# A change to a kernel

A Trainium2 kernel in Tile. Each change is traced through the code before it is run; then its result is given, and at the end why.

## The inputs

From the reference program:

~~~python
D_MODEL = 1024
BATCH = 1
SEQ = 256
DEPTH = 1
HEAD_DIM = 64
N_HEADS_DIL = 8
N_HEADS_MOBA = 8
N_HEADS_SELF = N_HEADS_DIL + N_HEADS_MOBA
DIL_WIDTH = N_HEADS_DIL * HEAD_DIM
MOBA_WIDTH = N_HEADS_MOBA * HEAD_DIM
MIX_WIDTH = DIL_WIDTH + MOBA_WIDTH
DILATION_PAIRS = ((128, 1), (512, 4), (2048, 16))
MOBA_BLOCK = 256
MOBA_TOPK = 3
MOBA_QCHUNK = 16
N_BUCKETS = 32
MAX_DISTANCE = 2048
N_MEM = 256
N_HEADS_MEM = 4
HEAD_DIM_MEM = D_MODEL // N_HEADS_MEM
D_FF = 2816
CONV_WIDTH = 3
EPS = 1e-6
NEG_INF = -1e30
DEPTH_2 = 2
GRID_W = 64
CTX_LEN = 256
N_Q_HEADS = 8
N_KV_HEADS = 2
GQA_GROUP = N_Q_HEADS // N_KV_HEADS
HEAD_DIM_2 = 128
ATTN_WIDTH = N_Q_HEADS * HEAD_DIM_2
KV_WIDTH = N_KV_HEADS * HEAD_DIM_2
ROPE_THETA = 10000.0
ROPE_FREQS = HEAD_DIM_2 // 4
Q_BLOCK = 128
ATTN_SCALE = 1.0 / math.sqrt(HEAD_DIM_2)
GMLP_WIDTH = D_MODEL
GMLP_GROUPS = 4
GMLP_GROUP_DIM = GMLP_WIDTH // GMLP_GROUPS
CHUNK = 128
CONV_WIDTH_2 = D_MODEL
CONV_KERNEL = 31
N_BRANCHES = 3
def setup_inputs(seed=0):
    out = dict(first_inputs(seed))
    for name, value in second_inputs(seed + 1).items():
        if name != "x":
            out[name + "_2"] = value
    return out
def setup_inputs(seed=0):
    import zlib
    import numpy as np
    out = dict(_drawn_inputs(seed))
    spreads = {}
    factors = {'g_out_dil': 4.975,
     'g_out_moba': 4.935,
     'g_cross': 8.0,
     'g_mem': 8.0,
     'g_ffn': 4.575,
     'conv_b': 6.783,
     'ctx_2': 2.95,
     'q_norm_g_2': 8.0,
     'k_norm_g_2': 8.0,
     'conv_b_2': 7.782,
     'conv_norm_b_2': 8.0}
    for name, (base, spread) in spreads.items():
        noise = np.random.default_rng([zlib.crc32(name.encode()), seed]).standard_normal(out[name].shape)
        drawn = base * np.exp(spread * noise) if base else spread * noise
        out[name] = __import__('jax').numpy.asarray(drawn.astype(out[name].dtype))
    for name, factor in factors.items():
        out[name] = (out[name] * factor).astype(out[name].dtype)
    return out
~~~

## The kernel

This version passes the check below. Parts that the changes do not touch are left out, as marked.

~~~python
import math
from contextlib import ExitStack
import numpy as np
import concourse.bass as bass
import concourse.tile as tile
from concourse import mybir
F32 = mybir.dt.float32
F32R = mybir.dt.float32r
AF = mybir.ActivationFunctionType
OP = mybir.AluOpType
AX = mybir.AxisListType
P = 128
T = 256
D = 1024
KD = D // P
EPS = 1e-6
NEG = -1e30
D_FF = 2816
NFF = D_FF // P
NREL = 383
TAPS = 31
PAD = 15
# ... lines 23 to 43 left out
    qa, ka, va, qb, kb, vb = (wi[:, i * 512 : (i + 1) * 512] for i in range(6))
# ... lines 45 to 73 left out
VEC = {}
# ... lines 75 to 108 left out
    add = np.zeros((16, NREL + 1), np.float32)
# ... lines 110 to 118 left out
def _fm(x):
    return np.ascontiguousarray(x.reshape(T, KD, P).transpose(2, 1, 0)).reshape(P, KD * T)
# ... lines 121 to 127 left out
    ada = a["ada_w_2"]
# ... lines 129 to 137 left out
    def __init__(self, tiles, joint):
        self.tiles, self.joint = tiles, joint
    def at(self, k, s=1):
        return self.tiles[k][:, s, :] if self.joint else self.tiles[k // 2][:, k % 2, :]
    def f32(self, k, s=1):
        return self.at(k, s).bitcast(F32)
class Build:
    def __init__(self, tc, ctx, aps):
        self.tc, self.nc = tc, tc.nc
        self.a = aps
        pool = lambda name, bufs, space=None: ctx.enter_context(
            tc.tile_pool(name=name, bufs=bufs, **({"space": space} if space else {})))
        self.cp = pool("consts", 1)
        self.tp = pool("temps", 10)
        self.st = pool("stats", 2)
        self.sm = pool("small", 8)
        self.xp = pool("bridge", 1)
        self.pm = pool("pmm", 5, bass.MemoryType.PSUM)
        self.px = pool("paux", 2, bass.MemoryType.PSUM)
        self.pada = pool("pada", 1, bass.MemoryType.PSUM)
        self.dp = pool("scratch", 1, bass.MemoryType.DRAM)
        self.ph = None
        self.ci = 0
# ... lines 161 to 163 left out
    def phase(self, slots, panels, raw, whole):
        if self.ph:
            self.ph.close()
        self.ph = ExitStack()
        pool = lambda name, bufs: self.ph.enter_context(
            self.tc.tile_pool(name=self.name(name), bufs=bufs, reuse_waits="tile"))
        self.sp, self.wp, self.rp, self.whole = pool("slots", slots), pool("panels", panels), pool("raw", raw), whole
    def low(self, n=100000):
        return self.tc.high_priority(offset=-n)
    def name(self, s):
        self.uid += 1
        return f"{self.stage}_{s}{self.uid}"
    def slot(self, dt=F32):
        return self.sp.tile([P, 2, T], dt, name=self.name("s"), tag="s")
    def temp(self):
        return self.tp.tile([P, 2, T], F32, name=self.name("t"), tag="t")
    def tiny(self, n):
        return self.sm.tile([P, n], F32, name=self.name("y"), tag=f"y{n}")
    def psum(self):
        return self.pm.tile([P, 2, T], F32, name=self.name("pm"), tag="pm")
    def patt(self):
        return self.psum().rearrange("p s t -> p (s t)")
    def paux(self):
        return self.px.tile([P, 512], F32, name=self.name("px"), tag="px")
    def act(self, n, joint, dt=F32):
        return Act([self.slot(dt) for _ in range(n if joint else n // 2)], joint)
    def vec(self, name, k=0, n=1):
        o = VEC[name] + k
        return self.vecs[:, o : o + n]
    def panels(self, nk=KD):
        nc = self.nc
        raws = []
        if self.whole:
            raw = self.rp.tile([P, 2048], F32, name=self.name("raw"), tag="raw")
            nc.sync.dma_start(raw, self.a["ws"][self.ci])
            raws = [raw[:, :1024], raw[:, 1024:]]
        else:
            for h in range(2):
                raw = self.rp.tile([P, 1024], F32, name=self.name("raw"), tag="raw")
# ... lines 203 to 207 left out
        for raw in raws:
            wh = self.wp.tile([P, 1024], F32R, name=self.name("wh"), tag="wh")
            wl = self.wp.tile([P, 1024], F32R, name=self.name("wl"), tag="wl")
# ... lines 211 to 213 left out
        return out
    def mm(self, ps, panel, act, s=1, k0=0, nk=KD, first=True, last=True):
        hi, lo = act
        wh, wl = panel
        for k in range(nk):
            a, b = wh[:, k * P : (k + 1) * P], wl[:, k * P : (k + 1) * P]
            x, y = hi.at(k0 + k, s), lo.at(k0 + k, s)
            self.nc.tensor.matmul(ps, a, x, start=first and k == 0, stop=False)
            self.nc.tensor.matmul(ps, a, y, start=False, stop=False)
            self.nc.tensor.matmul(ps, b, x, start=False, stop=last and k == nk - 1)
    def mm_tok(self, ps, panels, width, act, s, tt):
        hi, lo = act
        per = 1024 // width
        for k in range(KD):
# ... lines 228 to 233 left out
            self.nc.tensor.matmul(ps, x, wl[:, c], start=False, stop=k == KD - 1)
    def split(self, hi, lo, src, scale=None):
        nc = self.nc
        if scale is None:
            nc.scalar.copy(hi, src)
            nc.vector.tensor_tensor(lo, src, hi.bitcast(F32), OP.subtract)
        else:
            nc.scalar.activation(hi, src, AF.Copy, scale=scale)
            nc.vector.scalar_tensor_tensor(lo, src, scale, hi.bitcast(F32), OP.mult, OP.subtract)
    def stt(self, out, a, s, b, op0=OP.mult, op1=OP.mult):
        self.nc.vector.scalar_tensor_tensor(out, a, s, b, op0, op1)
    def add(self, out, a, b):
        self.nc.gpsimd.tensor_tensor(out, a, b, OP.add)
    def acc(self):
        return {"t": None, "n": 0, "last": None}
    def acc_add(self, acc, ap):
        if acc["last"] is not None:
            if acc["t"] is None:
                acc["t"] = acc["last"]
            else:
                if acc["n"] == 1:
                    t = self.st.tile([P, 2, T], F32, name=self.name("acc"), tag="acc", bufs=3)
                else:
                    t = acc["t"]
                self.add(t, acc["t"], acc["last"])
                acc["t"] = t
            acc["n"] += 1
        acc["last"] = ap
    def acc_sq(self, acc, src):
        t = self.temp()
        self.nc.scalar.activation(t, src, AF.Square)
        self.acc_add(acc, t)
    def acc_views(self, acc, joint, s):
        ts = [t for t in (acc["t"], acc["last"]) if t is not None]
        return [t[:, s, :] for t in ts] if joint else [t[:, h, :] for t in ts for h in range(2)]
    def total(self, views):
        ps = self.paux()[:, :T]
        for i, v in enumerate(views):
            self.nc.tensor.matmul(ps, self.ones, v, start=i == 0, stop=i == len(views) - 1)
        return ps
    def rstd(self, ps, n):
        r = self.st.tile([P, T], F32, name=self.name("rstd"), tag="rstd", bufs=4)
        self.nc.scalar.activation(r, ps, AF.Sqrt, bias=self.eps, scale=1.0 / n)
        self.nc.vector.reciprocal(r, r)
        return r
    def norm_stat(self, acc, n, joint=False, s=1):
        return self.rstd(self.total(self.acc_views(acc, joint, s)), n)
    def gain(self, src, nk, rstd, g, k0=0, dst=None):
        hi, lo = dst or (self.act(nk, False, F32R), self.act(nk, False, F32R))
        for u in range(nk // 2):
            t = self.temp()
            for j in range(2):
                k = 2 * u + j
                self.stt(t[:, j, :], src.at(k), self.vec(g, k), rstd)
            v = k0 // 2 + u
            self.split(hi.tiles[v], lo.tiles[v], t)
        return hi, lo
    def setup(self):
        nc, cp, a = self.nc, self.cp, self.a
        self.vecs = cp.tile([P, VEC["_n"]], F32, name="vecs")
        nc.gpsimd.dma_start(self.vecs, a["vec"])
        cst = cp.tile([P, 2 * P + 2 * T], F32, name="cst")
        nc.gpsimd.dma_start(cst, a["cst"])
        self.ident, self.flip = cst[:, :P], cst[:, P : 2 * P]
        self.cos, self.sin = cst[:, 2 * P : 2 * P + T], cst[:, 2 * P + T :]
        self.ones = cp.tile([P, P], F32, name="ones")
        nc.gpsimd.memset(self.ones, 1.0)
        self.eps = cp.tile([P, 1], F32, name="eps")
        nc.gpsimd.memset(self.eps, EPS)
        self.mods = []
    def load_act(self, src):
        into = self.act(KD, False)
        v = src.rearrange("p (u j t) -> p u j t", u=KD // 2, j=2)
        for u in range(KD // 2):
            self.nc.scalar.dma_start(into.tiles[u], v[:, u])
        return into
    def ada_setup(self):
        nc = self.nc
        c = self.vec("c", 0, 2 * KD)
        th = self.tiny(2 * KD)
        nc.scalar.activation(th, c, AF.Tanh, scale=0.5)
        self.sc = self.cp.tile([P, 2 * KD], F32, name="silu_c")
        self.stt(self.sc, th, 1.0, c, OP.add, OP.mult)
        nc.vector.tensor_scalar(self.sc, self.sc, 0.5, None, OP.mult)
    def ada_part(self, l, n):
        nc = self.nc
        if len(self.mods) <= l:
            self.mods.append(self.cp.tile([P, 48, 2], F32, name=f"mods{l}"))
            self.ada_at = 0
        c0 = self.ada_at
        n = min(n, 48 - c0)
        self.ada_at += n
        ps = self.paux()[:, : 2 * n].rearrange("p (c s) -> p c s", s=2)
        for c in range(c0, c0 + n):
            for h in range(2):
                raw = self.slot().rearrange("p s (a c) -> p (s a) c", a=2)
                o = (c % 2) * 1024 + h * 512
                nc.sync.dma_start(raw, self.a["ada"][l * 24 + c // 2][:, o : o + 512].rearrange("p (k c) -> p k c", k=4))
                for k in range(4):
                    kk = 4 * h + k
                    nc.tensor.matmul(ps[:, c - c0, :], raw[:, k, :], self.sc[:, 2 * kk : 2 * kk + 2],
                                     start=kk == 0, stop=kk == KD - 1)
        nc.vector.tensor_tensor(self.mods[l][:, c0 : c0 + n, :], ps,
                                self.vec(f"ada_b{l}", c0, n)[:, :, None].to_broadcast([P, n, 2]), OP.add)
    def ada_finish(self, l, part):
        name = {1: "mix_pre_g", 2: "mix_post_g", 4: "ffn_pre_g", 5: "ffn_post_g"}[part]
        b = self.vec(f"{name}{l}", 0, KD)[:, :, None].to_broadcast([P, KD, 2])
        m = self.mods[l][:, 8 * part : 8 * part + 8, :]
        if part in (1, 4):
            self.stt(m, m, 1.0, b, OP.add, OP.mult)
        else:
            self.nc.vector.tensor_tensor(m, m, b, OP.mult)
    def mod(self, l, part, k, s):
        return self.mods[l][:, part * 8 + k, s : s + 1]
    def pipe(self, gens, fill=iter(())):
        live, gens = [], list(gens)
        while gens or live:
            next(fill, None)
            if gens:
                live.insert(0, gens.pop(0))
            live = [g for g in live if next(g, self) is not self]
    def bias_tables(self):
        nc, a = self.nc, self.a
        rel = self.cp.tile([32, 16], F32, name="rel")
        nc.scalar.dma_start(rel, a["relT"])
        oh = self.temp().rearrange("p s t -> p (s t)")[:32, : NREL + 1]
        nc.scalar.dma_start(oh, a["onehot"])
        ad = self.temp().rearrange("p s t -> p (s t)")[:16, : NREL + 1]
        nc.scalar.dma_start(ad, a["addc"])
        ps = self.paux()
        nc.tensor.matmul(ps[:16, : NREL + 1], rel, oh, start=True, stop=True)
        row = self.temp().rearrange("p s t -> p (s t)")[:16, : NREL + 1]
        nc.vector.tensor_tensor(row, ps[:16, : NREL + 1], ad, OP.add)
        scr = self.dp.tile([16, NREL + 1], F32, name="relrow")
        nc.sync.dma_start(scr, row)
        self.tb = [self.slot() for _ in range(8)]
        for i in range(8):
            t = self.temp()
            nc.sync.dma_start(t, bass.AP(tensor=scr.tensor, offset=scr.offset + 2 * i * (NREL + 1),
                                         ap=[[1, P], [NREL + 1, 2], [1, T]]))
            ps = self.paux().rearrange("p (s t) -> p s t", s=2)
            nc.tensor.matmul(ps, self.flip, t, start=True, stop=True)
            nc.vector.tensor_copy(self.tb[i], ps)
    def qkv_first(self, u, qk, v):
        nc = self.nc
        for i in range(4):
            p = self.panels()
            ps = self.psum()
            for j in range(2):
                self.mm(ps[:, j, :], p[j], u)
            t = self.slot()
            nc.scalar.copy(t, ps)
            qk.append(t)
            yield
        p = self.panels() + self.panels()
        for tt in range(2):
            ps = self.patt()
            self.mm_tok(ps, p, 512, u, 1, tt)
            t = self.slot().rearrange("p s t -> p (s t)")
            nc.scalar.copy(t, ps)
            v.append(t)
            yield
# ... lines 396 to 401 left out
        ps = self.patt()
# ... lines 403 to 432 left out
    def attn_first(self, half, qk, v, fill):
        y, acc, po = Act([self.slot(), self.slot()], False), self.acc(), {}
        self.pipe([self.head_first(half, h, qk, v, y, acc, po) for h in range(8)], fill)
        return y, acc
    def mem_stat(self):
        m, acc = self.load_act(self.a["memT"]), self.acc()
# ... lines 439 to 441 left out
    def mem_proj(self, km, vm):
        nc = self.nc
        mh = self.mem_stat()
        for i in range(4):
            p = self.panels()
            ps = self.psum()
            for j in range(2):
                self.mm(ps[:, j, :], p[j], mh)
            t = self.slot()
            nc.scalar.copy(t, ps)
            km.tiles.append(t)
            yield
        for hf in range(2):
            p = self.panels() + self.panels()
            for tt in range(2):
                ps = self.patt()
                self.mm_tok(ps, p, 512, mh, 1, tt)
                t = self.slot().rearrange("p s t -> p (s t)")
                nc.scalar.copy(t, ps)
                vm.append(t)
                yield
    def head_mem(self, h, u, rb, km, vm, o):
        nc = self.nc
        p = self.panels()
        ps = self.psum()
        for j in range(2):
            self.mm(ps[:, j, :], p[j], u)
        q = self.slot()
        nc.vector.tensor_tensor(q, ps, rb, OP.mult)
        yield
        ps = self.psum()
        for qt in range(2):
            for dk in range(2):
                nc.tensor.matmul(ps[:, qt, :], q[:, dk, qt * P : (qt + 1) * P], km.at(2 * h + dk),
                                 start=dk == 0, stop=dk == 1)
        s, sm = self.softmax_1(ps, 2, None, 1.0 / 16)
        yield
        pt = self.softmax_2(s, sm, 2)[0]
        yield
        po = self.psum()
        for dk in range(2):
            for kt in range(2):
                f = 256 * h + 128 * dk
                nc.tensor.matmul(po[:, dk, :], vm[(f // 512) * 2 + kt][:, f % 512 : f % 512 + P], pt[:, kt, :],
                                 start=kt == 0, stop=kt == 1)
        self.split(o[0].tiles[h], o[1].tiles[h], po)
    def first_block(self):
        nc, a = self.nc, self.a
        x = self.load_act(a["xT"])
        self.ada_setup()
        self.ada_part(0, 8)
        acc = self.acc()
        for u in range(4):
            self.acc_sq(acc, x.tiles[u])
        r = self.norm_stat(acc, D)
        u = self.gain(x, KD, r, "g_mix")
        self.ada_part(0, 4)
        self.bias_tables()
        self.stage = "qkva"
        qa, va, qb, vb = [], [], [], []
        for _ in self.qkv_first(u, qa, va):
            pass
        self.stage = "atta"
        ya, sa = self.attn_first(0, qa, va, self.qkv_first(u, qb, vb))
        self.stage = "attb"
        km, vm = Act([], False), []
        fill = self.mem_proj(km, vm)
        yb, sb = self.attn_first(1, qb, vb, fill)
        ra, rb = self.norm_stat(sa, 512), self.norm_stat(sb, 512)
        for _ in fill:
            pass
        self.stage = "out"
        y = (self.act(KD, False, F32R), self.act(KD, False, F32R))
        self.gain(ya, 4, ra, "g_out_dil", 0, y)
        self.gain(yb, 4, rb, "g_out_moba", 4, y)
        self.ada_part(0, 6)
        x, acc = self.residual(x, y)
        self.stage = "cross"
        u = (self.act(KD, False, F32R), self.act(KD, False, F32R))
        for k in range(KD):
            g = self.vec("g_cross", k)
            nc.scalar.activation(u[0].at(k), x.at(k), AF.Copy, scale=g)
            self.stt(u[1].at(k), x.at(k), g, u[0].f32(k), OP.mult, OP.subtract)
        r = self.norm_stat(acc, D)
        rb = r[:, None, :].to_broadcast([P, 2, T])
        o = (self.act(KD, False, F32R), self.act(KD, False, F32R))
        self.pipe([self.head_mem(h, u, rb, km, vm, o) for h in range(4)])
        self.ada_part(0, 6)
        self.stage = "omem"
        x, acc = self.residual(x, o)
        self.ada_part(0, 6)
        r = self.norm_stat(acc, D)
        self.stage = "ffn"
        f = self.gain(x, KD, r, "g_ffn")
        hid = (self.act(NFF, False, F32R), self.act(NFF, False, F32R))
        for i in range(NFF):
            p = self.panels()
            ps = self.psum()
            for j in range(2):
                self.mm(ps[:, j, :], p[j], f)
            t = self.temp()
            z, w = t[:, 0, :], t[:, 1, :]
            nc.vector.tensor_scalar(z, ps[:, 0, :], self.vec("cw2", i), self.vec("cb", i), OP.mult, OP.add)
            self.stt(z[:, 1:], ps[:, 0, : T - 1], self.vec("cw1", i), z[:, 1:], OP.mult, OP.add)
            self.stt(z[:, 2:], ps[:, 0, : T - 2], self.vec("cw0", i), z[:, 2:], OP.mult, OP.add)
            nc.scalar.activation(w, z, AF.Silu)
            nc.vector.tensor_tensor(w, w, ps[:, 1, :], OP.mult)
            self.split(hid[0].at(i), hid[1].at(i), w)
        self.stage = "down"
        xn = self.act(KD, False)
        acc = self.acc()
        for i in range(4):
            ps = self.psum()
            ks = [(k, min(8, NFF - k)) for k in range(0, NFF, 8)]
            ch = [self.panels(nk) for _, nk in ks]
            for j in range(2):
                for (k, nk), p in zip(ks, ch):
                    self.mm(ps[:, j, :], p[j], hid, k0=k, nk=nk, first=k == 0, last=k + nk == NFF)
            nc.vector.tensor_tensor(xn.tiles[i], ps, x.tiles[i], OP.add)
            self.acc_sq(acc, xn.tiles[i])
        self.ada_part(0, 48)
        return xn, self.norm_stat(acc, D)
    def residual(self, x, act):
        xn, acc = self.act(KD, False), self.acc()
        for i in range(4):
            p = self.panels()
            ps = self.psum()
            for j in range(2):
                self.mm(ps[:, j, :], p[j], act)
            self.nc.vector.tensor_tensor(xn.tiles[i], ps, x.tiles[i], OP.add)
            self.acc_sq(acc, xn.tiles[i])
        return xn, acc
    def softmax_1(self, ps, kt, rq, scale):
# ... lines 575 to 605 left out
    def parts(self, joint, u):
        return [(0, u, 0), (1, u, 1)] if joint else [(0, 2 * u, 1), (1, 2 * u + 1, 1)]
    def modulate(self, l, at, x, rstds, joint, ss):
        hi, lo = self.act(KD, joint, F32R), self.act(KD, joint, F32R)
        for s in ss:
            for k in range(KD):
                if k % 2 == 0:
                    t2 = self.temp()
                t = t2[:, k % 2, :]
                o, sh = hi.at(k, s), self.mod(l, at, k, s)
                self.stt(t, x.at(k, s), self.mod(l, at + 1, k, s), rstds[s])
                self.nc.scalar.activation(o, t, AF.Identity, bias=sh)
                self.stt(lo.at(k, s), t, sh, o.bitcast(F32), OP.add, OP.subtract)
        return hi, lo
    def pair_mm(self, joint, act, nk=KD):
        p = self.panels()
        if joint:
            out = []
            for j in range(2):
                ps = self.psum()
                for s in range(2):
                    self.mm(ps[:, s, :], p[j], act[j], s)
                out.append(ps)
            return out, None
        ps = self.psum()
        for j in range(2):
            self.mm(ps[:, j, :], p[j], act[j])
        return [ps[:, 0, :], ps[:, 1, :]], ps
    def unit_view(self, t, joint, k):
        return t.tiles[k] if joint else t.at(k)
    def half_temp(self, joint):
        t = self.temp()
        return t if joint else t[:, 0, :]
    def gates(self, joint, h):
        out = []
        for i in range(4):
            pss, whole = self.pair_mm(joint, (h, h))
            for ps in pss if joint else [whole]:
                t = self.slot()
                self.nc.scalar.activation(t, ps, AF.Tanh, scale=0.5)
                out.append(t)
        return Act(out, joint)
    def merge(self, joint, h, br, m, first):
        nc = self.nc
        for k in range(KD):
            (o, g), _ = self.pair_mm(joint, (br, h))
            th = self.half_temp(joint)
            nc.scalar.activation(th, g, AF.Tanh, scale=0.5)
            d = self.unit_view(m, joint, k)
            if first:
                self.stt(d, th, 1.0, o, OP.add, OP.mult)
            else:
                self.stt(th, th, 1.0, o, OP.add, OP.mult)
                self.add(d, d, th)
    def merge_last(self, joint, g, br, m):
        ms = (self.act(KD, joint, F32R), self.act(KD, joint, F32R))
        for i in range(4):
            pss, whole = self.pair_mm(joint, (br, br))
            for u, ps in ([(2 * i, pss[0]), (2 * i + 1, pss[1])] if joint else [(i, whole)]):
                t, d = g.tiles[u], m.tiles[u]
                self.stt(t, t, 1.0, ps, OP.add, OP.mult)
                self.nc.vector.tensor_tensor(d, d, t, OP.add)
                self.split(ms[0].tiles[u], ms[1].tiles[u], d, 0.5)
        return ms
    def conv_branch(self, l, joint, h):
        nc = self.nc
        y, acc = Act([], joint), None
        if joint:
            yd = self.dp.tile([KD, P, 2, T], F32, name="yspill")
        tap = self.cp.tile([P, TAPS * KD], F32, name=f"tap{l}", tag="tap")
        nc.vector.tensor_scalar(tap, self.vec(f"tap{l}_0", 0, TAPS * KD), 0.5, None, OP.mult)
        for k in range(KD):
            (a, b), _ = self.pair_mm(joint, (h, h))
            th = self.half_temp(joint)
            nc.scalar.activation(th, b, AF.Tanh, scale=0.5)
            if joint or k % 2 == 0:
                gt = self.slot()
            g = gt if joint else gt[:, k % 2, :]
            self.stt(g, th, 1.0, a, OP.add, OP.mult)
            with self.low(4300 if joint else 2300):
                if joint or k % 2 == 0:
                    y.tiles.append(self.slot())
                o = self.unit_view(y, joint, k)
                for i, j in enumerate([PAD] + [j for j in range(TAPS) if j != PAD]):
                    w = tap[:, j * KD + k : j * KD + k + 1]
                    if i == 0:
                        nc.vector.tensor_scalar(o, g, w, self.vec(f"conv_b{l}", k), OP.mult, OP.add)
                        continue
                    d = j - PAD
                    to, fr = slice(max(0, -d), T - max(0, d)), slice(max(0, d), T - max(0, -d))
                    if joint:
                        self.stt(o[:, :, to], g[:, :, fr], w, o[:, :, to], OP.mult, OP.add)
                    else:
                        self.stt(o[:, to], g[:, fr], w, o[:, to], OP.mult, OP.add)
                if joint or k % 2:
                    u = k if joint else k // 2
                    if u == 0:
                        acc = self.st.tile([P, 2, T], F32, name=self.name("ysum"), tag="ysum", bufs=1)
                        nc.gpsimd.tensor_copy(acc, y.tiles[u])
                    else:
                        self.add(acc, acc, y.tiles[u])
                    if joint:
                        nc.gpsimd.dma_start(yd[u], y.tiles[u])
        return (yd if joint else y), acc
    def conv_norm(self, l, joint, y, acc):
        nc = self.nc
        if joint:
            yd, y = y, self.act(KD, True)
            for u in range(KD):
                nc.gpsimd.dma_start(y.tiles[u], yd[u])
        ss = (0, 1) if joint else (1,)
        mu = self.st.tile([P, 2, T], F32, name=self.name("mu"), tag="ysum", bufs=1)
        for s in ss:
            ps = self.total([acc[:, s, :]] if joint else [acc[:, 0, :], acc[:, 1, :]])
            nc.vector.tensor_scalar(mu[:, s, :], ps, 1.0 / D, None, OP.mult)
        mb = mu if joint else mu[:, 1:2, :].to_broadcast([P, 2, T])
        ac2 = self.acc()
        for t in y.tiles:
            nc.gpsimd.tensor_tensor(t, t, mb, OP.subtract)
            self.acc_sq(ac2, t)
        hv = self.cp.tile([P, 2 * KD], F32, name=f"hv{l}", tag="hv")
        nc.vector.tensor_scalar(hv[:, :KD], self.vec(f"conv_norm_g{l}", 0, KD), 0.5, None, OP.mult)
        nc.vector.tensor_scalar(hv[:, KD:], self.vec(f"conv_norm_b{l}", 0, KD), 0.5, None, OP.mult)
        rs = {s: self.norm_stat(ac2, D, joint, s) for s in ss}
        hi, lo = self.act(KD, joint, F32R), self.act(KD, joint, F32R)
        for u, t in enumerate(y.tiles):
            if joint:
                for s in ss:
                    nc.vector.tensor_tensor(t[:, s, :], t[:, s, :], rs[s], OP.mult)
            else:
                nc.vector.tensor_tensor(t, t, rs[1][:, None, :].to_broadcast([P, 2, T]), OP.mult)
            th = self.temp()
            for v, k in ([(slice(0, 2), u)] if joint else [(0, 2 * u), (1, 2 * u + 1)]):
                g, b = hv[:, k : k + 1], hv[:, KD + k : KD + k + 1]
                nc.scalar.activation(th[:, v, :], t[:, v, :], AF.Tanh, bias=b, scale=g)
                nc.vector.tensor_scalar(t[:, v, :], t[:, v, :], g, b, OP.mult, OP.add)
            self.stt(t, th, 1.0, t, OP.add, OP.mult)
            self.split(hi.tiles[u], lo.tiles[u], t)
        return hi, lo
    def gmlp_branch(self, l, joint, h):
        nc = self.nc
        ss = (0, 1) if joint else (1,)
        wst = self.cp.tile([P, 512], F32, name=f"wst{l}", tag="wst")
        nc.scalar.dma_start(wst, self.a["wsT"][l])
        bs = self.cp.tile([P, 4, P], F32, name=f"bs{l}", tag="bs")
        nc.scalar.dma_start(bs, self.a["bs"][l].rearrange("o (g p) -> o g p", g=4).to_broadcast([P, 4, P]))
        n = 2 * len(ss)
        ssq = self.cp.tile([P, n, 2], F32, name=f"ssq{l}", tag="ssq")
# ... lines 754 to 766 left out
        sv = self.cp.tile([P, n], F32, name=f"ssv{l}", tag="ssv")
# ... lines 768 to 774 left out
        for i in range(4):
# ... lines 776 to 781 left out
            for u in ((2 * i, 2 * i + 1) if joint else (i,)):
                px = self.paux().rearrange("p (s t) -> p s t", s=2)
                for v, c, s in self.parts(joint, u):
                    for tt in range(2):
                        nc.tensor.matmul(px[:, v, tt * P : (tt + 1) * P], gv[s, tt, c // 4][:, (c % 4) * P : (c % 4 + 1) * P],
                                         wst[:, (c // 2) * P : (c // 2 + 1) * P], start=True, stop=True)
                t = self.temp()
                for v, c in ([(slice(0, 2), u)] if joint else [(slice(0, 1), 2 * u), (slice(1, 2), 2 * u + 1)]):
                    w = (v.stop - v.start) * 2
                    self.stt(t[:, v, :].rearrange("p s (c t) -> p (s c) t", c=2),
                             px[:, v, :].rearrange("p s (c t) -> p (s c) t", c=2), self.vec(f"gmlp_norm_g{l}", c),
                             bs[:, c // 2, None, :].to_broadcast([P, w, P]), OP.mult, OP.add)
                nc.vector.tensor_tensor(t, t, gus[u % 2 if joint else 0], OP.mult)
                self.split(hi.tiles[u], lo.tiles[u], t)
        return hi, lo
    def rope_tables(self, l):
        nc = self.nc
        out = {}
        for n in ("q", "k"):
            t = self.slot()
            g = self.vec(f"{n}_norm_g{l}")
            nc.vector.tensor_scalar(t[:, 0, :], self.cos, g, None, OP.mult)
            nc.vector.tensor_scalar(t[:, 1, :], self.sin, g, None, OP.mult)
            out[n] = t
        return out
    def rope(self, out, src, tab):
        nc = self.nc
        t = self.temp()
        nc.vector.tensor_tensor(t[:, 0, :], src, tab[:, 0, :], OP.mult)
        nc.vector.tensor_tensor(t[64:, 1, :], src[:64], tab[:64, 1, :], OP.mult)
        nc.vector.tensor_tensor(t[:64, 1, :], src[64:], tab[64:, 1, :], OP.mult)
        self.add(out, t[:, 0, :], t[:, 1, :])
    def keys(self, l, joint, h, hc, tab):
        nc = self.nc
        ks = [self.slot(), self.slot()]
        p = self.panels()
        g = self.vec(f"k_norm_g{l}")
        srcs = {}
        for j in range(2):
            ps = self.psum()
            for s in range(2):
                self.mm(ps[:, s, :], p[j], (h if s or joint else hc), s)
            sq = self.temp()
            nc.scalar.activation(sq, ps, AF.Square)
            r = [self.rstd(self.total([sq[:, s, :]]), P) for s in range(2)]
            self.stt(ks[j][:, 0, :], ps[:, 0, :], g, r[0])
            t = self.temp()[:, 0, :]
            nc.vector.tensor_tensor(t, ps[:, 1, :], r[1], OP.mult)
            self.rope(ks[j][:, 1, :], t, tab)
        return ks
    def values(self, joint, h, hc):
        nc = self.nc
        p = self.panels()
        vs = []
        for s in range(2):
            ps = self.psum()
            for tt in range(2):
                self.mm_tok(ps[:, tt, :], p, 256, (h if s or joint else hc), s, tt)
            t = self.slot()
            nc.scalar.copy(t, ps)
            vs.append(t)
        return vs
    def attn_branch(self, l, joint, h, hc):
        nc = self.nc
        ss = (0, 1) if joint else (1,)
        tab = self.rope_tables(l)
        ks = self.keys(l, joint, h, hc, tab["k"])
        vs = self.values(joint, h, hc)
        n = len(ss) * 2
        qs = []
        rq = self.cp.tile([P, KD, n], F32, name=f"rq{l}", tag="rq")
        for i in range(4):
            pss, whole = self.pair_mm(joint, (h, h))
            pr = self.paux()[:, : 2 * n].rearrange("p (a b) -> p a b", a=2)
            for j in range(2):
                hd = 2 * i + j
                q = self.slot() if joint else (self.slot() if j == 0 else qs[-1][0])
                if joint or j == 0:
                    sq = self.temp()
# ... lines 861 to 908 left out
        return hi, lo
    def post(self, l, at, joint, x, y, acc, ss, stat=True):
        nc = self.nc
        out = {}
        for s in ss:
            r = self.norm_stat(acc, D, joint, s)
            px = self.paux()[:, :T] if stat else None
            for k in range(KD):
                if k % 2 == 0:
                    t2, q2 = self.temp(), self.temp() if stat else None
                t, d = t2[:, k % 2, :], x.at(k, s)
                self.stt(t, y.at(k, s), self.mod(l, at, k, s), r)
                if k % 2:
                    self.add(d, d, t)
                else:
                    nc.vector.tensor_tensor(d, d, t, OP.add)
                if stat:
                    q = q2[:, k % 2, :]
                    nc.scalar.activation(q, d, AF.Square)
                    nc.tensor.matmul(px, self.ones, q, start=k == 0, stop=k == KD - 1)
            if stat:
                out[s] = self.rstd(px, D)
        return out
    def linear_out(self, joint, act, y, acc=None, add=False):
        nc = self.nc
        for i in range(4):
            pss, whole = self.pair_mm(joint, (act, act))
            for u, ps in ([(2 * i, pss[0]), (2 * i + 1, pss[1])] if joint else [(i, whole)]):
                t = y.tiles[u]
                if add:
                    nc.vector.tensor_tensor(t, t, ps, OP.add)
                else:
                    nc.scalar.copy(t, ps)
                if acc is not None:
                    self.acc_sq(acc, t)
    def layer(self, l, x, rs):
        nc = self.nc
        joint = l == 0
        ss = (0, 1) if joint else (1,)
        self.stage = f"L{l}mod"
        if not joint:
            self.ada_part(1, 12)
            self.ada_finish(1, 2)
            self.ada_finish(1, 4)
        h = self.modulate(l, 0, x, rs, joint, ss)
        hc = None if joint else self.modulate(l, 0, x, rs, False, (0,))
        self.stage = f"L{l}conv"
        y, ya = self.conv_branch(l, joint, h)
        self.stage = f"L{l}gmlp"
        g = self.gmlp_branch(l, joint, h)
        self.stage = f"L{l}mg"
        m = self.act(KD, joint)
        self.merge(joint, h, g, m, True)
        self.stage = f"L{l}att"
        at = self.attn_branch(l, joint, h, hc)
        self.stage = f"L{l}cn"
        c = self.conv_norm(l, joint, y, ya)
        self.stage = f"L{l}ma"
        self.merge(joint, h, at, m, False)
        self.stage = f"L{l}gc"
        gc = self.gates(joint, h)
        self.stage = f"L{l}mc"
        ms = self.merge_last(joint, gc, c, m)
        self.stage = f"L{l}wo"
        y, acc = self.act(KD, joint), self.acc()
        self.linear_out(joint, ms, y, acc)
        self.ada_part(1, 12 if joint else 8)
        if not joint:
            self.ada_finish(1, 5)
        self.stage = f"L{l}post"
        rs = self.post(l, 2, joint, x, y, acc, ss)
        self.stage = f"L{l}mod2"
        h = self.modulate(l, 3, x, rs, joint, ss)
        y, acc = self.act(KD, joint), self.acc()
        for f in range(4):
            self.stage = f"L{l}ff{f}"
            hid = (self.act(KD, joint, F32R), self.act(KD, joint, F32R))
            for i in range(4):
                pss, whole = self.pair_mm(joint, (h, h))
                for u, ps in ([(2 * i, pss[0]), (2 * i + 1, pss[1])] if joint else [(i, whole)]):
                    t = self.temp()
                    nc.scalar.activation(t, ps, AF.Relu)
                    nc.vector.tensor_tensor(t, t, t, OP.mult)
                    self.split(hid[0].tiles[u], hid[1].tiles[u], t)
            self.stage = f"L{l}fg{f}"
            self.linear_out(joint, hid, y, acc if f == 3 else None, f > 0)
        if joint:
            self.ada_part(1, 20)
            self.ada_finish(1, 1)
        self.stage = f"L{l}post2"
        return self.post(l, 5, joint, x, y, acc, ss, joint)
    def run(self):
        nc, a = self.nc, self.a
        self.setup()
        x = Act([self.xp.tile([P, 2, T], F32, name=f"x{k}") for k in range(KD)], True)
        self.phase(36, 5, 3, True)
        xf, r = self.first_block()
        self.stage = "final"
        rs = {}
        for s in range(2):
            px = self.paux()[:, :T]
            for k in range(KD):
                d = x.at(k, s)
                if s:
                    self.stt(d, xf.at(k), self.vec("g_final", k), r)
                else:
                    nc.scalar.dma_start(d, a["ctxT"].rearrange("p (k t) -> p k t", k=KD)[:, k])
                if k % 2 == 0:
                    q2 = self.temp()
                nc.scalar.activation(q2[:, k % 2, :], d, AF.Square)
                nc.tensor.matmul(px, self.ones, q2[:, k % 2, :], start=k == 0, stop=k == KD - 1)
            rs[s] = self.rstd(px, D)
        for part in (1, 2, 4, 5):
            self.ada_finish(0, part)
        self.phase(48, 4, 3, False)
        rs = self.layer(0, x, rs)
        self.phase(30, 6, 4, True)
        self.layer(1, x, rs)
        o = a["out"].rearrange("p (k t) -> p k t", k=KD)
        for k in range(KD):
            nc.sync.dma_start(o[:, k], x.at(k))
        self.ph.close()
_IN = ["ws", "ada", "vec", "xT", "memT", "ctxT", "relT", "onehot", "addc", "cst", "wsT", "bs"]
def build(tc, *aps):
    with ExitStack() as ctx:
        Build(tc, ctx, dict(zip(_IN + ["out"], aps))).run()
def kernel(**inputs):
# ... lines 1036 to 1040 left out
    for n in _IN:
        arrays[f"in_{n}"] = a[n]
        args.append(nc.dram_tensor(f"in_{n}", a[n].shape, mybir.dt.from_np(a[n].dtype), kind="ExternalInput").ap())
    args.append(nc.dram_tensor("out_0", (P, KD * T), F32, kind="ExternalOutput").ap())
# ... lines 1045 to 1050 left out
~~~

## The check

Each version is built for the chip and then run in the instruction-level simulator with its race detector on. The run must end, and the outputs must be finite and agree with the reference within bounds. A version can fail by a data race, a semaphore race, a deadlock, NaN or inf, wrong values, a read of memory that it has not written, or a refusal by the build. The simulator fills memory that was never written with NaN and refuses most reads of bytes that still belong to an earlier tile. Tile gives a tile its slot at its first write; tiles of one tag take their slots in the order in which the code first writes them, while other ready work may be reordered; a deadlock over slots is found when the kernel is built. The race detector takes semaphore waits and drains, with what follows from them, as order. Queue order serves between TensorE's matmuls and transposes, except in the row-tile case below; on another engine it does not order a compute instruction's write after an earlier compute instruction's read, whatever the distance. It also counts as data races, when nothing orders them, two engines on one PSUM bank and 32-partition quadrant, reads included; two matmuls from different row tiles of one tiling mode into one bank and quadrant; and two Pool instructions in which different Q7 cores both read or both write the same 16 partitions, the cores being counted from each operand's start partition. A wait on an engine's compute instruction covers its earlier compute instructions. Most reads of SBUF or PSUM bytes last written under another tensor's name are refused, padding included.

## Change 1, to the kernel above

~~~diff
--- before.py
+++ after.py
@@ -148,7 +148,7 @@
         pool = lambda name, bufs, space=None: ctx.enter_context(
             tc.tile_pool(name=name, bufs=bufs, **({"space": space} if space else {})))
         self.cp = pool("consts", 1)
-        self.tp = pool("temps", 10)
+        self.tp = pool("temps", 9)
         self.st = pool("stats", 2)
         self.sm = pool("small", 8)
         self.xp = pool("bridge", 1)
@@ -175,6 +175,10 @@
         return f"{self.stage}_{s}{self.uid}"
     def slot(self, dt=F32):
         return self.sp.tile([P, 2, T], dt, name=self.name("s"), tag="s")
+    def xslot(self):
+        return self.xp.tile([P, 2, T], F32, name=self.name("x"), tag="x", bufs=KD)
+    def side(self, tag, bufs=2):
+        return self.tp.tile([P, 2, T], F32, name=self.name(tag), tag=tag, bufs=bufs)
     def temp(self):
         return self.tp.tile([P, 2, T], F32, name=self.name("t"), tag="t")
     def tiny(self, n):
@@ -259,8 +263,8 @@
                 acc["t"] = t
             acc["n"] += 1
         acc["last"] = ap
-    def acc_sq(self, acc, src):
-        t = self.temp()
+    def acc_sq(self, acc, src, t=None):
+        t = self.temp() if t is None else t
         self.nc.scalar.activation(t, src, AF.Square)
         self.acc_add(acc, t)
     def acc_views(self, acc, joint, s):
@@ -272,7 +276,7 @@
             self.nc.tensor.matmul(ps, self.ones, v, start=i == 0, stop=i == len(views) - 1)
         return ps
     def rstd(self, ps, n):
-        r = self.st.tile([P, T], F32, name=self.name("rstd"), tag="rstd", bufs=4)
+        r = self.st.tile([P, T], F32, name=self.name("rstd"), tag="rstd", bufs=6)
         self.nc.scalar.activation(r, ps, AF.Sqrt, bias=self.eps, scale=1.0 / n)
         self.nc.vector.reciprocal(r, r)
         return r
@@ -315,26 +319,21 @@
         self.sc = self.cp.tile([P, 2 * KD], F32, name="silu_c")
         self.stt(self.sc, th, 1.0, c, OP.add, OP.mult)
         nc.vector.tensor_scalar(self.sc, self.sc, 0.5, None, OP.mult)
-    def ada_part(self, l, n):
-        nc = self.nc
-        if len(self.mods) <= l:
-            self.mods.append(self.cp.tile([P, 48, 2], F32, name=f"mods{l}"))
-            self.ada_at = 0
-        c0 = self.ada_at
-        n = min(n, 48 - c0)
-        self.ada_at += n
-        ps = self.paux()[:, : 2 * n].rearrange("p (c s) -> p c s", s=2)
-        for c in range(c0, c0 + n):
-            for h in range(2):
-                raw = self.slot().rearrange("p s (a c) -> p (s a) c", a=2)
-                o = (c % 2) * 1024 + h * 512
-                nc.sync.dma_start(raw, self.a["ada"][l * 24 + c // 2][:, o : o + 512].rearrange("p (k c) -> p k c", k=4))
-                for k in range(4):
-                    kk = 4 * h + k
-                    nc.tensor.matmul(ps[:, c - c0, :], raw[:, k, :], self.sc[:, 2 * kk : 2 * kk + 2],
-                                     start=kk == 0, stop=kk == KD - 1)
-        nc.vector.tensor_tensor(self.mods[l][:, c0 : c0 + n, :], ps,
-                                self.vec(f"ada_b{l}", c0, n)[:, :, None].to_broadcast([P, n, 2]), OP.add)
+    def ada_all(self, l):
+        nc = self.nc
+        m = self.cp.tile([P, 48, 2], F32, name=f"mods{l}")
+        self.mods.append(m)
+        with self.low():
+            for c in range(48):
+                ps = self.pada.tile([P, 2], F32, name=self.name("pada"), tag="pada")
+                for h in range(2):
+                    raw = self.tp.tile([P, 4, P], F32, name=self.name("ada"), tag="ada", bufs=4)
+                    o = (c % 2) * 1024 + h * 512
+                    nc.sync.dma_start(raw, self.a["ada"][l * 24 + c // 2][:, o : o + 512].rearrange("p (k c) -> p k c", k=4))
+                    for k in range(4):
+                        kk = 4 * h + k
+                        nc.tensor.matmul(ps, raw[:, k, :], self.sc[:, 2 * kk : 2 * kk + 2], start=kk == 0, stop=kk == KD - 1)
+                nc.vector.tensor_tensor(m[:, c, :], ps, self.vec(f"ada_b{l}", c).to_broadcast([P, 2]), OP.add)
     def ada_finish(self, l, part):
         name = {1: "mix_pre_g", 2: "mix_post_g", 4: "ffn_pre_g", 5: "ffn_post_g"}[part]
         b = self.vec(f"{name}{l}", 0, KD)[:, :, None].to_broadcast([P, KD, 2])
@@ -489,13 +488,12 @@
         nc, a = self.nc, self.a
         x = self.load_act(a["xT"])
         self.ada_setup()
-        self.ada_part(0, 8)
+        self.ada_all(0)
         acc = self.acc()
         for u in range(4):
             self.acc_sq(acc, x.tiles[u])
         r = self.norm_stat(acc, D)
         u = self.gain(x, KD, r, "g_mix")
-        self.ada_part(0, 4)
         self.bias_tables()
         self.stage = "qkva"
         qa, va, qb, vb = [], [], [], []
@@ -514,7 +512,6 @@
         y = (self.act(KD, False, F32R), self.act(KD, False, F32R))
         self.gain(ya, 4, ra, "g_out_dil", 0, y)
         self.gain(yb, 4, rb, "g_out_moba", 4, y)
-        self.ada_part(0, 6)
         x, acc = self.residual(x, y)
         self.stage = "cross"
         u = (self.act(KD, False, F32R), self.act(KD, False, F32R))
@@ -526,10 +523,8 @@
         rb = r[:, None, :].to_broadcast([P, 2, T])
         o = (self.act(KD, False, F32R), self.act(KD, False, F32R))
         self.pipe([self.head_mem(h, u, rb, km, vm, o) for h in range(4)])
-        self.ada_part(0, 6)
         self.stage = "omem"
         x, acc = self.residual(x, o)
-        self.ada_part(0, 6)
         r = self.norm_stat(acc, D)
         self.stage = "ffn"
         f = self.gain(x, KD, r, "g_ffn")
@@ -559,7 +554,6 @@
                     self.mm(ps[:, j, :], p[j], hid, k0=k, nk=nk, first=k == 0, last=k + nk == NFF)
             nc.vector.tensor_tensor(xn.tiles[i], ps, x.tiles[i], OP.add)
             self.acc_sq(acc, xn.tiles[i])
-        self.ada_part(0, 48)
         return xn, self.norm_stat(acc, D)
     def residual(self, x, act):
         xn, acc = self.act(KD, False), self.acc()
@@ -641,7 +635,7 @@
         for i in range(4):
             pss, whole = self.pair_mm(joint, (h, h))
             for ps in pss if joint else [whole]:
-                t = self.slot()
+                t = self.xslot() if joint else self.slot()
                 self.nc.scalar.activation(t, ps, AF.Tanh, scale=0.5)
                 out.append(t)
         return Act(out, joint)
@@ -684,7 +678,7 @@
             self.stt(g, th, 1.0, a, OP.add, OP.mult)
             with self.low(4300 if joint else 2300):
                 if joint or k % 2 == 0:
-                    y.tiles.append(self.slot())
+                    y.tiles.append(self.side("y") if joint else self.slot())
                 o = self.unit_view(y, joint, k)
                 for i, j in enumerate([PAD] + [j for j in range(TAPS) if j != PAD]):
                     w = tap[:, j * KD + k : j * KD + k + 1]
@@ -707,34 +701,43 @@
                     if joint:
                         nc.gpsimd.dma_start(yd[u], y.tiles[u])
         return (yd if joint else y), acc
-    def conv_norm(self, l, joint, y, acc):
-        nc = self.nc
-        if joint:
-            yd, y = y, self.act(KD, True)
-            for u in range(KD):
-                nc.gpsimd.dma_start(y.tiles[u], yd[u])
+    def conv_stat(self, l, joint, y, acc):
+        nc = self.nc
         ss = (0, 1) if joint else (1,)
-        mu = self.st.tile([P, 2, T], F32, name=self.name("mu"), tag="ysum", bufs=1)
+        mu = self.st.tile([P, 2, T], F32, name=self.name("mu"), tag="mu", bufs=1)
         for s in ss:
             ps = self.total([acc[:, s, :]] if joint else [acc[:, 0, :], acc[:, 1, :]])
             nc.vector.tensor_scalar(mu[:, s, :], ps, 1.0 / D, None, OP.mult)
         mb = mu if joint else mu[:, 1:2, :].to_broadcast([P, 2, T])
         ac2 = self.acc()
-        for t in y.tiles:
+        for u in range(KD if joint else KD // 2):
+            if joint:
+                t = self.side("y")
+                nc.sync.dma_start(t, y[u])
+            else:
+                t = y.tiles[u]
             nc.gpsimd.tensor_tensor(t, t, mb, OP.subtract)
-            self.acc_sq(ac2, t)
+            self.acc_sq(ac2, t, self.side("yq"))
+        rs = {s: self.norm_stat(ac2, D, joint, s) for s in ss}
+        return mu, rs
+    def conv_norm(self, l, joint, y, mu, rs):
+        nc = self.nc
+        ss = (0, 1) if joint else (1,)
         hv = self.cp.tile([P, 2 * KD], F32, name=f"hv{l}", tag="hv")
         nc.vector.tensor_scalar(hv[:, :KD], self.vec(f"conv_norm_g{l}", 0, KD), 0.5, None, OP.mult)
         nc.vector.tensor_scalar(hv[:, KD:], self.vec(f"conv_norm_b{l}", 0, KD), 0.5, None, OP.mult)
-        rs = {s: self.norm_stat(ac2, D, joint, s) for s in ss}
         hi, lo = self.act(KD, joint, F32R), self.act(KD, joint, F32R)
-        for u, t in enumerate(y.tiles):
+        for u in range(KD if joint else KD // 2):
             if joint:
+                t = self.side("y")
+                nc.sync.dma_start(t, y[u])
+                nc.gpsimd.tensor_tensor(t, t, mu, OP.subtract)
                 for s in ss:
                     nc.vector.tensor_tensor(t[:, s, :], t[:, s, :], rs[s], OP.mult)
             else:
+                t = y.tiles[u]
                 nc.vector.tensor_tensor(t, t, rs[1][:, None, :].to_broadcast([P, 2, T]), OP.mult)
-            th = self.temp()
+            th = self.side("yq")
             for v, k in ([(slice(0, 2), u)] if joint else [(0, 2 * u), (1, 2 * u + 1)]):
                 g, b = hv[:, k : k + 1], hv[:, KD + k : KD + k + 1]
                 nc.scalar.activation(th[:, v, :], t[:, v, :], AF.Tanh, bias=b, scale=g)
@@ -794,11 +797,11 @@
                 nc.vector.tensor_tensor(t, t, gus[u % 2 if joint else 0], OP.mult)
                 self.split(hi.tiles[u], lo.tiles[u], t)
         return hi, lo
-    def rope_tables(self, l):
+    def rope_tables(self, l, joint):
         nc = self.nc
         out = {}
         for n in ("q", "k"):
-            t = self.slot()
+            t = self.xslot() if joint else self.slot()
             g = self.vec(f"{n}_norm_g{l}")
             nc.vector.tensor_scalar(t[:, 0, :], self.cos, g, None, OP.mult)
             nc.vector.tensor_scalar(t[:, 1, :], self.sin, g, None, OP.mult)
@@ -844,7 +847,7 @@
     def attn_branch(self, l, joint, h, hc):
         nc = self.nc
         ss = (0, 1) if joint else (1,)
-        tab = self.rope_tables(l)
+        tab = self.rope_tables(l, joint)
         ks = self.keys(l, joint, h, hc, tab["k"])
         vs = self.values(joint, h, hc)
         n = len(ss) * 2
@@ -946,12 +949,11 @@
         joint = l == 0
         ss = (0, 1) if joint else (1,)
         self.stage = f"L{l}mod"
-        if not joint:
-            self.ada_part(1, 12)
-            self.ada_finish(1, 2)
-            self.ada_finish(1, 4)
         h = self.modulate(l, 0, x, rs, joint, ss)
-        hc = None if joint else self.modulate(l, 0, x, rs, False, (0,))
+        if joint:
+            xd = self.dp.tile([KD, P, 2, T], F32, name="xspill")
+            for k in range(KD):
+                nc.sync.dma_start(xd[k], x.tiles[k])
         self.stage = f"L{l}conv"
         y, ya = self.conv_branch(l, joint, h)
         self.stage = f"L{l}gmlp"
@@ -960,21 +962,27 @@
         m = self.act(KD, joint)
         self.merge(joint, h, g, m, True)
         self.stage = f"L{l}att"
+        hc = None if joint else self.modulate(l, 0, x, rs, False, (0,))
         at = self.attn_branch(l, joint, h, hc)
         self.stage = f"L{l}cn"
-        c = self.conv_norm(l, joint, y, ya)
+        mu, rn = self.conv_stat(l, joint, y, ya)
+        if not joint:
+            c = self.conv_norm(l, joint, y, mu, rn)
         self.stage = f"L{l}ma"
         self.merge(joint, h, at, m, False)
         self.stage = f"L{l}gc"
+        if joint:
+            c = self.conv_norm(l, joint, y, mu, rn)
         gc = self.gates(joint, h)
         self.stage = f"L{l}mc"
         ms = self.merge_last(joint, gc, c, m)
         self.stage = f"L{l}wo"
         y, acc = self.act(KD, joint), self.acc()
         self.linear_out(joint, ms, y, acc)
-        self.ada_part(1, 12 if joint else 8)
-        if not joint:
-            self.ada_finish(1, 5)
+        if joint:
+            x = Act([self.xslot() for _ in range(KD)], True)
+            for k in range(KD):
+                nc.sync.dma_start(x.tiles[k], xd[k])
         self.stage = f"L{l}post"
         rs = self.post(l, 2, joint, x, y, acc, ss)
         self.stage = f"L{l}mod2"
@@ -992,18 +1000,15 @@
                     self.split(hid[0].tiles[u], hid[1].tiles[u], t)
             self.stage = f"L{l}fg{f}"
             self.linear_out(joint, hid, y, acc if f == 3 else None, f > 0)
-        if joint:
-            self.ada_part(1, 20)
-            self.ada_finish(1, 1)
         self.stage = f"L{l}post2"
-        return self.post(l, 5, joint, x, y, acc, ss, joint)
+        return x, self.post(l, 5, joint, x, y, acc, ss, joint)
     def run(self):
         nc, a = self.nc, self.a
         self.setup()
-        x = Act([self.xp.tile([P, 2, T], F32, name=f"x{k}") for k in range(KD)], True)
-        self.phase(36, 5, 3, True)
+        self.phase(34, 5, 3, True)
         xf, r = self.first_block()
         self.stage = "final"
+        x = Act([self.xslot() for _ in range(KD)], True)
         rs = {}
         for s in range(2):
             px = self.paux()[:, :T]
@@ -1020,10 +1025,13 @@
             rs[s] = self.rstd(px, D)
         for part in (1, 2, 4, 5):
             self.ada_finish(0, part)
-        self.phase(48, 4, 3, False)
-        rs = self.layer(0, x, rs)
-        self.phase(30, 6, 4, True)
-        self.layer(1, x, rs)
+        self.phase(45, 4, 3, False)
+        self.ada_all(1)
+        x, rs = self.layer(0, x, rs)
+        for part in (1, 2, 4, 5):
+            self.ada_finish(1, part)
+        self.phase(28, 5, 4, True)
+        x, _ = self.layer(1, x, rs)
         o = a["out"].rearrange("p (k t) -> p k t", k=KD)
         for k in range(KD):
             nc.sync.dma_start(o[:, k], x.at(k))
~~~

### Trace

1. The diff, hunk by hunk:
   - `temps` goes from 10 to 9 default buffers. `xslot` (pool `bridge`, tag `x`, 8 buffers) and `side` (pool `temps`, 2 buffers by default) appear.
   - `acc_sq` accepts a target; `rstd` goes from 4 to 6 buffers.
   - `ada_part` becomes `ada_all`, with tag `ada` (4 buffers, `temps`) and the one-bank pool `pada`. The `ada_part` calls in `first_block` go.
   - Joint gates, joint rope tables and x move to tag `x`; joint conv output moves to tag `y`.
   - `conv_norm` splits into `conv_stat` and `conv_norm`, with tags `mu`, `y`, `yq` and two reads of `yd`.
   - `layer` spills x to `xspill`, reloads it, moves `hc`, and returns x.
   - Phases become 34/5/3, 45/4/3 and 28/5/4.

2. PSUM. `pm` has 5 tiles of 2x256x4 = 2048 B, one bank each; `px` has 2; `pada` has 1 once its [P,2] tile is padded to a bank. The sum is 8 of 8. In `ada_all`, kk runs 0..7: kk=0 starts the group, kk=7 stops it, and VectorE evacuates it. For c=1 the same bank is a new tile, so its first matmul follows c=0's read. One group is open at a time. Closed.

3. Can tag `ada` block itself? Column c uses two tiles, h=0 and h=1, so four buffers hold two columns. For c=2 the first tile waits for the four matmuls of c=0, h=0, which need only `silu_c` and the arrived DMA. At c=47 the slice is `ada[l*24+23]` with o = 1024 and 1536, ending at 2048, in range as before. `self.vec(...)` is [P,1], broadcast to [P,2], matching both other operands. `low()` changes priority, not dependencies. `ada_finish` for layer 0 and layer 1 comes later in the code, and reads the same `mods` tiles. No cycle.

4. Tag `yq` has two buffers while `acc_sq` keeps partial tiles. Trip 1: last=t1. Trip 2: t=t1, last=t2. Trip 3 writes t3 into t1's slot, and `add(T, t1, t2)` is coded after that write. Does t3 wait on something that needs t3? The add reads only t1 and t2 and writes tag `acc`; it can go on Pool while ScalarE waits. Trip 4 adds t3 into T, and trip 8 leaves T and t8 for `acc_views`. Pool's subtraction for trip 4 needs a `y` slot held until the Square of trip 2, already complete. Progress continues.

5. Tag `x`. The eight x tiles are written in `run`, read by `modulate`, and stored to `xd`. Rope tables then take two slots, gates take eight, and the reload takes eight after `merge_last`. The old x has no reader after its spill, since `x` is rebound before `post`. Every `xd[k]` and `yd[u]` is written before its readers under the same DRAM tile, so Tile supplies the DMA completion wait that the Trainium skill's DMA page requires. Layer 1 receives the returned x and uses `self.slot()` for gates and tables, so nothing evicts it.

6. Slots in phase 2. With all queries made: h 16, m 8, keys 2, values 2, queries 8, giving 36. If each head writes two outputs before its query is freed, the eighth head peaks at 36 + 16 - 7 = 45. That equals the new count. Parts of `attn_branch` are left out, so this is only a plausibility figure. After that, h 16, m 8 and c 16 make 40; gates sit in tag `x`. Nothing printed overfills it.

7. Live statistics. One tile of the `rs` coming into layer 1 stays until `hc`, and `conv_stat` in layer 0 holds two until `conv_norm`, against six buffers. `mu` has its own tag, and `ysum` is read before `mu` is needed further. No problem.

8. Does SBUF still hold everything? A slot is 2048 B, a panel tile 4096 B in two tags, a raw tile 8192 B whole or 4096 B halved.
   - Old phases: 36x2+40+24 = 136 KiB; 48x2+32+12 = 140; 30x2+48+32 = 140.
   - New phases: 68+40+24 = 132; 90+32+12 = 134; 56+40+32 = 128.
   - `temps`: old 20 KiB; new t 18 + y 4 + yq 4 + ada 8 = 34 KiB. These tags live in a pool open for the whole kernel.
   - `bridge`: 16 KiB in both.
   - `stats`: old acc 6 + rstd 4 + ysum 2 = 12; new 6+6+2+2 = 16.

   The peak grows from 188 to 200 KiB before constants.

9. Constants in bytes: cst 768x4 = 3072; ones 512; eps 32 if padded; silu_c 64; mods 768; rel 64; tap 992; hv 64; wst 2048; bs 2048; ssq 32, ssv 32, rq 128. That is 9856 B. Added to 204800 B it makes 214656 B. The Trainium skill's SBUF page gives 224 KiB active less a 16 KiB descriptor scratch, about 208 KiB = 212992 B. The excess is 1664 B before `vecs`. `VEC` is left out, yet the two tap tables alone are 2x248 columns = 1984 B, and the other names used bring it near 3.5 KB; the `small` pool adds more. The new total is near 214.5 KiB.

10. Does that sum contradict the passing version? The old one is 192512 + 9856 + about 3500 + about 1500 = 207368 B, below 212992 B by about 5.5 KiB. It fits, so the count is consistent, and growth of 12 KiB exceeds the slack. The slot reductions give back 6 KiB at the peak against 18 KiB added.

11. Weighing. Ordering, PSUM and tag rotation hold on the printed lines. The space total passes the usable limit in phase 2, and in phase 1 as well (132 KiB, 2 KiB less) once `vecs` is counted. It would be met at the build, before anything runs. The remaining doubt is the exact limit of the builder and the left-out lines. Forecast: the build refuses the kernel for lack of SBUF.

Verdict before the run: the build refuses it (chance of passing: 36 in 100).

### Result

The version was refused by the build.

~~~text
ValueError: Not enough space for pool "start_raw3" with 24 kb per partition, max_allocated=0 in MemoryType.SB. There was 20.03125 kb per partition left
  Pool allocated at kernel.py:168
  line 1054, in kernel: build(tc, *args)
  line 1041, in build: with ExitStack() as ctx:
~~~

## Trying a fix

Steps 8 to 11 found it: `start_raw3` wants 24 KiB and 20.03125 remain. The phase pools thus have 68 + 40 + 20.03125 = 128.03125 KiB; phase 2 needs 134. Supply 6 KiB: `ada` from four to two, `rstd` back to four.

~~~diff
--- before.py
+++ after.py
@@ -277,5 +277,5 @@
         return ps
     def rstd(self, ps, n):
-        r = self.st.tile([P, T], F32, name=self.name("rstd"), tag="rstd", bufs=6)
+        r = self.st.tile([P, T], F32, name=self.name("rstd"), tag="rstd", bufs=4)
         self.nc.scalar.activation(r, ps, AF.Sqrt, bias=self.eps, scale=1.0 / n)
         self.nc.vector.reciprocal(r, r)
@@ -328,5 +328,5 @@
                 ps = self.pada.tile([P, 2], F32, name=self.name("pada"), tag="pada")
                 for h in range(2):
-                    raw = self.tp.tile([P, 4, P], F32, name=self.name("ada"), tag="ada", bufs=4)
+                    raw = self.tp.tile([P, 4, P], F32, name=self.name("ada"), tag="ada", bufs=2)
                     o = (c % 2) * 1024 + h * 512
                     nc.sync.dma_start(raw, self.a["ada"][l * 24 + c // 2][:, o : o + 512].rearrange("p (k c) -> p k c", k=4))
~~~

The patch frees 4 + 2 = 6 KiB, so the phases get 134.03125 KiB against 132, 134 and 128: 32 bytes spare at the peak. Each `ada` tile is freed by its own four matmuls. Printed code holds at most three `rstd` tiles in `post`, and layer 1 carries one until `hc`; left-out lines may need more. The slot counts 34, 45 and 28 and nine temps are tight and untested, so a hidden deadlock is the main risk. Chance of passing: 72 in 100.

The patched version passed the check.

The pass confirms that 6 KiB suffices, and that two `ada` and four `rstd` buffers, 45 slots and nine temps build and run in the simulator; it was not run on a chip. The patch cures the fault for the check by a real reduction. It gives up two weight tiles of load-ahead and the added `rstd` buffers. Neither hunk was tested alone. Only 32 bytes remain in the second phase, by the try's count.

## Why change 1 failed

The deciding rule is the build's: a pool must fit in what the open pools leave of a partition, which the Trainium skill's SBUF page puts at about 208 KiB usable. Before the change, the `ada` loads and the joint conv output took phase slots, so they reused space already counted. The new tags `ada`, `y` and `yq` lie in `temps`, and `mu` and two more `rstd` buffers lie in `stats`; both pools are open for the whole kernel and are counted in every phase.

On a chip. The build refuses this version, so no program exists and nothing reaches a chip.

The trace in hindsight. Steps 8 to 10 decided it, and their growth of 18 KiB in the long-lived pools against 6 given back at the peak holds. Step 9 rested on a guess for `VEC` and the `small` pool, together near 5000 B. With a 208 KiB limit, the message implies 13.97 KiB for constants and small tiles, against the trace's roughly 14.5, so the guess was close. Step 6 rested on left-out lines of `attn_branch`; the failing build did not test it, but the patched version passed with 45 slots, so that count is enough. The message prints what was left and not the builder's full limit, but it shows that the excess is refused already in the first phase, as step 11 allowed.

To carry over. When a change adds tags or buffers to a pool that stays open for the whole kernel, add up tile bytes times buffers over the tags of all open pools for every phase and compare the sum, constants included, with the usable SBUF per partition.
